# A change to a kernel

A Trainium2 kernel in raw Bass. Each change is traced through the code before it is run; then its result is given, and at the end why.

## The inputs

From the reference program:

~~~python
D_MODEL = 1024
BATCH = 1
SEQ = 256
DEPTH = 1
MEM_LEN = 256
HEAD_DIM = 64
MIX_WIDTH = D_MODEL
DA_WIDTH = MIX_WIDTH // 2
SB_WIDTH = MIX_WIDTH - DA_WIDTH
DA_HEADS = DA_WIDTH // (2 * HEAD_DIM)
DA_V = 2 * HEAD_DIM
SB_HEADS = SB_WIDTH // HEAD_DIM
DA_Q_COLS = DA_HEADS * 2 * HEAD_DIM
DA_K_COLS = DA_HEADS * 2 * HEAD_DIM
DA_V_COLS = DA_HEADS * DA_V
SB_COLS = SB_HEADS * HEAD_DIM
IN_COLS = DA_Q_COLS + DA_K_COLS + DA_V_COLS + 3 * SB_COLS
ROT_DIM = HEAD_DIM // 4
ROPE_THETA = 500000.0
X_HEADS = 4
X_HEAD_DIM = D_MODEL // X_HEADS
D_FF = 4 * D_MODEL
Q_BLOCK = 128
EPS = 1e-6
ROPE_THETA_2 = 10000.0
NORM_EPS = 1e-6
NEG = -1e30
NSA_HEADS = 12
NSA_KV_GROUPS = 3
NSA_HPG = NSA_HEADS // NSA_KV_GROUPS
CMP_BLOCK = 32
CMP_STRIDE = 16
CMP_HIDDEN = 256
SLC_BLOCK = 64
SLC_TOPK = 16
WIN_SIZE = 512
SLC_Q_BLOCK = 64
WIN_Q_BLOCK = 128
DIL_PAIRS = ((128, 1), (512, 4), (2048, 16))
DIL_GROUPS = len(DIL_PAIRS)
DIL_HPG = 4
DIL_HEADS = DIL_GROUPS * DIL_HPG
def setup_inputs(seed=0):
    out = dict(first_inputs(seed))
    for name, value in second_inputs(seed + 1).items():
        if name != "x":
            out[name + "_2"] = value
    return out
def setup_inputs(seed=0):
    import zlib
    import numpy as np
    out = dict(_drawn_inputs(seed))
    spreads = {}
    factors = {'lambda_k1': 3.127,
     'lambda_q2': 3.306,
     'g_subln': 4.834,
     'g_cross': 8.0,
     'g_mem': 8.0,
     'g_mlp': 3.211,
     'norm1_g_2': 7.557,
     'q_norm_a_2': 8.0,
     'k_norm_cmp_2': 8.0,
     'k_norm_slc_2': 8.0,
     'k_norm_win_2': 8.0,
     'cmp_k_pos_2': 5.913,
     'q_norm_b_2': 8.0,
     'k_norm_b_2': 8.0,
     'norm2_g_2': 8.825,
     'cmp_v_pos_2': 6.064}
    for name, (base, spread) in spreads.items():
        noise = np.random.default_rng([zlib.crc32(name.encode()), seed]).standard_normal(out[name].shape)
        drawn = base * np.exp(spread * noise) if base else spread * noise
        out[name] = __import__('jax').numpy.asarray(drawn.astype(out[name].dtype))
    for name, factor in factors.items():
        out[name] = (out[name] * factor).astype(out[name].dtype)
    return out
~~~

## The kernel

This version passes the check below. Parts that the changes do not touch are left out, as marked.

~~~python
import math
from contextlib import ExitStack
import numpy as np
import concourse.bass as bass
from concourse import mybir
D = 1024
S = 256
P = 128
NT = S // P
KT = D // P
HD = 64
EPS = 1e-6
NEG = -1e30
# ... lines 14 to 27 left out
C_CAUS, C_STR, C_DIL = 708, 836, 964
C_ALL = C_DIL + 3 * 384
def constants():
# ... lines 31 to 51 left out
    for g, (win, dil) in enumerate(DIL):
        for t in range(NT):
            d = (t * P + i)[:, None] - np.arange((t + 1) * P)[None, :]
            ok = (d >= 0) & (d % dil == 0) & (d <= win)
# ... lines 56 to 58 left out
def build(nc, a, out):
    f32, f32r, bf16, i32 = (mybir.dt.float32, mybir.dt.float32r, mybir.dt.bfloat16, mybir.dt.int32)
    ALU, ACT, AX = mybir.AluOpType, mybir.ActivationFunctionType, mybir.AxisListType
    ctx = ExitStack()
    with ctx:
# ... lines 64 to 72 left out
        xn = sb("xn", [P, NT, D])
# ... lines 74 to 78 left out
        idle_in = xn[:, 0, 0:P // 2].bitcast(bf16)
        AR = sb("arena", [P, 16712])
        ST = sb("small", [P, 1702])
# ... lines 82 to 125 left out
        sqb = xn[:, :, :].rearrange("p t c -> p (t c)")[:, 0:1536]
# ... lines 127 to 208 left out
        mx_done = sem("mx_done")
# ... lines 210 to 250 left out
        def row_strip(parts, x, k0, first=False, last=False, mode="acc"):
            strips.append(dict(mode=mode, w=D, x=x, k0=k0, first=first, last=last))
# ... lines 253 to 305 left out
        W1_PARTS = [(kT.rearrange("p (k n) -> p k n", n=256), "cmp_k_w1_2", 8, 6),
# ... lines 307 to 310 left out
                    (xn[:, 1, 512:1024].rearrange("p (k n) -> p k n", n=256), "cmp_v_w1_2", 14, 2)]
        half_of = {}
        for n, (_, _, s) in enumerate(halves):
            if s is not None:
# ... lines 315 to 363 left out
        units = []
        for t, hs in [(0, (0, 1)), (0, (2, 3)), (1, (0,)), (1, (1,)), (1, (2,)), (1, (3,))]:
            w = P * (t + 1)
            segs = []
            for c in range(2):
                for hh in hs:
                    r = slice(64 * c, 64 * c + 64)
                    segs.append(dict(
                        row=64 * c, qk=[(qaT[r, 256 * hh + P * t:256 * hh + P * t + P], kaT[r, 256 * hh:256 * hh + w])],
                        v=[u_va[:, k, P * hh:P * hh + P] for k in range(t + 1)], vw=P))
            units.append(dict(kind="diff", t=t, hs=hs, w=w, segs=segs, pr=pr1, mask=(w - P, maskb(C_CAUS, P))))
        U_X = len(units)
        for hh in range(4):
            qk = [[(qxT[:, 256 * k + P * t:256 * k + P * t + P], kmT[:, 256 * k:256 * k + 256])
                   for k in (2 * hh, 2 * hh + 1)] for t in range(NT)]
            units.append(dict(kind="cross", hs=(hh,), w=256, segs=[dict(qk=x) for x in qk], pr=pr1))
        U_A = len(units)
        for t in range(NT):
            w = P * (t + 1)
            n = 4 if t == 0 else 2
            for u in range(12 // n):
                hs = tuple(range(n * u, n * u + n, 2)) + tuple(range(n * u + 1, n * u + n, 2))
                segs = []
                for hh in hs:
                    r = slice(64 * (hh % 2), 64 * (hh % 2) + 64)
                    g = hh // 4
                    segs.append(dict(
# ... lines 391 to 393 left out
                units.append(dict(kind="dil", t=t, hs=hs, w=w, segs=segs, pr=pr2,
                                  mask=(0, maskb(C_DIL + 384 * (hs[0] // 4) + P * t, w))))
        U_N = len(units)
        for t in range(NT):
            w = P * (t + 1)
            for u, branches in [(u, (0, 1)) for u in range(6)] if t == 0 else [(u, (b,)) for u in range(6) for b in range(2)]:
                hs = (2 * u, 2 * u + 1)
                segs = []
                for hh in hs:
                    r = slice(64 * (hh % 2), 64 * (hh % 2) + 64)
                    g = hh // 4
                    for b in branches:
                        vcol, kc = (VS, VW)[b], 768 * b + 256 * g
                        segs.append(dict(
                            row=r.start, qk=[(qT[r, 256 * (hh // 2) + P * t:256 * (hh // 2) + P * t + P], kT[r, kc:kc + w])],
                            v=[u2[:, k, vcol + 64 * g:vcol + 64 * g + 64] for k in range(t + 1)], vw=64))
                units.append(dict(kind="nsa", t=t, hs=hs, w=w, segs=segs, pr=pr2, branches=branches,
                                  mask=(w - P, maskb(C_CAUS, P))))
        NU = len(units)
        for u in units:
            u["pv"] = u["segs"][:len(u["hs"])] if u["kind"] == "diff" else u["segs"]
            u["blocks"] = len(u["pv"]) * u["w"] // P
        dil_den, dil_nm = small(24), small(24)
        def den_of(n):
            u = units[n]
            if u["kind"] == "dil":
                b, k = 12 * u["t"] + u["hs"][0], len(u["segs"])
                return [x[:, b:b + k].rearrange("p (s r) -> p r s", r=2) for x in (dil_den, dil_nm)]
            k = len(u["segs"])
            return [x[:, 4 * n:4 * n + k].rearrange("p (r s) -> p r s", r=2) for x in (den, nmx)]
# ... lines 424 to 439 left out
        def scores_of(n):
            half = bank(4 - (4 if n >= U_A else 2) * (n % 2), 2).rearrange("p (r x) -> p r x", r=2)[:, :, 0:256]
            return half.rearrange("p r (s w) -> p r s w", w=units[n]["w"])
# ... lines 443 to 452 left out
        def fill_src(n):
            return h if n in GAINS else xn
# ... lines 455 to 459 left out
        def _(sp):
# ... lines 461 to 474 left out
            for n, (src, size, s) in enumerate(halves):
# ... lines 476 to 512 left out
                with nc.allow_non_contiguous_dma(reason="one factor per partition"):
# ... lines 514 to 521 left out
        def _(pool):
# ... lines 523 to 542 left out
            for s in range(NS):
# ... lines 544 to 546 left out
                if s == IN2 + 13:
                    pool.wait_ge(dl_weights, 1)
                    for t in range(NT):
# ... lines 550 to 554 left out
                        G.tensor_tensor(u2[:, t, 512:768], u2[:, t, 512:768], u2[:, t, 768:1024],
                                        ALU.add).then_inc(pool_step, 1)
                        pool.wait_ge(pool_step, 2 * t + 2)
                        G.tensor_tensor(xn[:, t, 768:1024], u2[:, t, 512:768], u2[:, t, 1024:1280],
                                        ALU.add).then_inc(dl_mixed, 1)
# ... lines 560 to 569 left out
                            d1 = min(d0 + size, c1)
                            x = nc.gpsimd.tensor_tensor(LO[s % 2][:, 2048 * q + d0:2048 * q + d1], RAW[n % 3][:, d0:d1],
                                                        HI[s % 2][:, 2048 * q + d0:2048 * q + d1].bitcast(f32),
                                                        ALU.subtract)
                        if i == len(parts) - 1:
                            x.then_inc(lo_done, 1)
        @block.scalar
        def _(act):
            chain = [0]
            def link(ins):
                chain[0] += 1
                ins.then_inc(act_step, 1)
                act.wait_ge(act_step, chain[0])
            def norm_stats(i, src):
                junk = AR[:, 4096:5120] if i == 0 else sq_junk
                for t in range(NT):
                    link(nc.scalar.activation(xn[:, t, :] if i == 1 else junk, src[:, t, :], ACT.Square,
                                              accum_out=ss_n[:, 2 * i + t:2 * i + t + 1]))
                c = slice(2 * i, 2 * i + 2)
                link(nc.scalar.activation(nr_n[:, c], ss_n[:, c], ACT.Ln, scale=1.0 / D, bias=eps))
                nc.scalar.activation(y0_n[:, c], nr_n[:, c], ACT.Exp, scale=-0.5).then_inc(norm_sq, 1)
            strip_n = [0]
            def hi(s, part=None):
                assert s == strip_n[0]
                strip_n[0] += part != 0
                for q, n in enumerate(half_of[s]):
                    if part is not None and q != part:
                        continue
                    if s >= 2:
                        weights_free(act, s - 2, q)
                    for i, (c0, c1) in enumerate(pieces(s, q, halves[n][1])):
                        if i == 0 and n == 2:
                            act.wait_ge(raw_part[2], 16)
                        else:
                            raw_wait(act, n)
                        nc.scalar.activation(HI[s % 2][:, 2048 * q + c0:2048 * q + c1], RAW[n % 3][:, c0:c1],
                                             ACT.Copy).then_inc(hi_done, 1)
            tb = [0]
            fill = [0]
            def fill_hi(b0=0, b1=4):
                buf, done = FILLS[fill[0]]
                act.wait_ge(strip_done, done)
                for b in range(b0, b1):
                    t, kh = b % 2, b // 2
                    if fill[0] in GAINS:
                        act.wait_ge(tb_gain, 4 * list(GAINS).index(fill[0]) + b + 1)
                    else:
                        act.wait_ge(tb_done, tb[0] + 1)
                    dst = fill_view(fill[0], 0)[:, 4 * kh:4 * kh + 4, :]
                    src = bank(tb_at(tb[0])).rearrange("p (k u) -> p k u", u=P)
                    nc.scalar.activation(dst[:, :, P * t:P * t + P], src, ACT.Copy).then_inc(tb_hi, 1)
                    tb[0] += 1
                fill[0] += b1 == 4
            def fill_hi_between(s, stats=lambda: None):
                fill_hi(0, 2)
                hi(s, 0)
                fill_hi(2, 4)
                stats()
                hi(s, 1)
            def row_stats(i, src, ready):
                act.wait_ge(src_ready, ready)
                norm_stats(i, src)
            def exps(n):
                u = units[n]
                dn, nm = den_of(n)
                act.wait_ge(mx_done, n + 1)
                if n >= 2:
                    act.wait_ge(tr_done, n - 1)
                last = len(u["segs"]) - 1
                sc, per = scores_of(n), (last + 1) // 2
                for i in range(last + 1):
                    c = slice(u["w"] * i, u["w"] * i + u["w"])
                    dst = u["pr"][n % 2][:, c]
# ... lines 643 to 648 stand in the diff
                        x.then_inc(ex_done, 1)
            act.wait_ge(rope_arg, 1)
            nc.scalar.activation(lame[:, 0:1], eps, ACT.Sin)
            def split(buf, src, k0):
                for k in range(k0, k0 + 4):
                    c = slice(S * k, S * k + S)
                    nc.scalar.activation(XH[buf][:, c], src[:, c], ACT.Copy,
                                         scale=gT[:, KT * buf + k:KT * buf + k + 1]).then_inc(split_hi, 1)
            act.wait_ge(gT_loaded, 16)
            act.wait_ge(xT_loaded[0], 16)
            split(0, xT, 0)
            def first_hi(n, i):
                if i == 0:
                    act.wait_ge(raw_part[n], 16)
                else:
                    raw_wait(act, n)
                nc.scalar.activation(HI[0][:, 2048 * n + 1024 * i:2048 * n + 1024 * i + 1024],
                                     RAW[n][:, 1024 * i:1024 * i + 1024], ACT.Copy).then_inc(hi_done, 1)
            first_hi(0, 1)
            act.wait_ge(xT_loaded[1], 16)
            split(0, xT, 4)
            first_hi(1, 0)
            first_hi(1, 1)
            strip_n[0] = 1
            hi(1, 0)
            act.wait_ge(rope_arg, 2)
            nc.scalar.activation(scs, ang, ACT.Sin).then_inc(rope_sin, 1)
            hi(1, 1)
            act.wait_ge(x_loaded, 16)
            norm_stats(0, h)
            hi(2)
            hi(3)
            act.wait_ge(memT_loaded, 16)
            split(1, memT, 0)
            split(1, memT, 4)
            hi(4, 0)
            act.wait_ge(mem_loaded, 16)
            norm_stats(1, memx)
            hi(4, 1)
            act.wait_ge(lam_arg, 1)
            nc.scalar.activation(lame, lams, ACT.Exp).then_inc(lam_exp, 1)
            tb[0] += 4
            hi(5)
            hi(6)
            hi(7)
            for n in range(U_X):
                exps(n)
                if n >= 4:
                    hi(8, n - 4)
            def sb_to_hi(half):
                act.wait_ge(z_pv, 2 * half + 2)
                nc.scalar.activation(sb_cols(XH, half), bank(2), ACT.Copy).then_inc(sb_hi, 1)
            def ya_to_hi(t):
                act.wait_ge(ya_done, t + 1)
                nc.scalar.activation(ya_cols(XH, t), ya_tile, ACT.Copy, scale=gsub).then_inc(ya_hi, 1)
            hi(9)
            for half in range(2):
                js = (2 * half, 2 * half + 1)
                if half == 1:
                    sb_to_hi(0)
                for j in js:
                    act.wait_ge(z_done, j + 1)
                    if j >= 2:
                        act.wait_ge(z_cum, j - 1)
                    link(nc.scalar.activation(wide(sbz[j % 2]), z_bank(j), ACT.Abs))
                if half == 1:
                    ya_to_hi(0)
                for j in js:
                    link(nc.scalar.activation(sbz[j % 2], sbz[j % 2], ACT.Exp, scale=-1.0))
                for j in js:
                    nc.scalar.activation(sbz[j % 2], sbz[j % 2], ACT.Ln, bias=1.0).then_inc(z_ln, 1)
                if half == 0:
                    act.wait_ge(sub_sq, 1)
                    link(nc.scalar.activation(y0_s, ss_s, ACT.Ln, scale=1.0 / P, bias=eps))
                if half == 0:
# ... lines 724 to 726 left out
                    nc.scalar.activation(y0_s, y0_s, ACT.Exp, scale=-0.5).then_inc(sub_y0, 1)
# ... lines 728 to 741 left out
            def cross_exps(n):
                act.wait_ge(mx_done, n + 1)
# ... lines 744 to 749 left out
            def cross_scale(n):
                act.wait_ge(xden_done, n - U_X + 1)
                for t in range(NT):
                    p = pr1[n % 2][:, 256 * t:256 * t + 256]
                    x = nc.scalar.activation(p, p, ACT.Copy, scale=den[:, 4 * n + t:4 * n + t + 1])
# ... lines 755 to 817 left out
            nc.scalar.activation(y0_n[:, 8:12], nr_n[:, 8:12], ACT.Exp, scale=-0.5).then_inc(norm_sq, 1)
# ... lines 819 to 821 left out
            for t in range(NT):
                nc.scalar.activation(h[:, t, :], hg[:, t, :], ACT.Copy,
                                     scale=rstd_n[:, 8 + t:9 + t]).then_inc(h_scaled, 1)
# ... lines 825 to 830 left out
            def head_roots(i, heads, n=1):
                act.wait_ge(hn_ss, i + 1)
                m = 2 * heads
                link(nc.scalar.activation(y0_h[:, 0:m], ss_h[:, 0:m], ACT.Ln, scale=1.0 / HD, bias=eps))
                nc.scalar.activation(y0_h[:, 0:m], y0_h[:, 0:m], ACT.Exp, scale=-0.5).then_inc(hn_y0, n)
            def u2_scaled(c, col=None):
# ... lines 837 to 839 left out
                col = U2_COLS[c] if col is None else col
                for t in range(NT):
                    x = nc.scalar.activation(u2[:, t, col:col + w], bank(b0 + t)[:, 0:w], ACT.Copy,
                                             scale=r45[:, t:t + 1])
# ... lines 844 to 859 left out
            nc.scalar.activation(hu, hu, ACT.Sigmoid, scale=2.0 * math.sqrt(2.0 / math.pi)).then_inc(ge_sig, 1)
# ... lines 861 to 864 left out
            link(nc.scalar.activation(y0_h[0:15, 0:3], ss_h[0:15, 0:3], ACT.Ln, scale=1.0 / HD, bias=eps[0:15, :]))
            nc.scalar.activation(y0_h[0:15, 0:3], y0_h[0:15, 0:3], ACT.Exp, scale=-0.5).then_inc(kc_y0, 1)
# ... lines 867 to 916 left out
        def _(dve):
# ... lines 918 to 930 left out
            def newton(r, ss, y0, width):
# ... lines 932 to 934 left out
                if n <= 3:
                    cols = [(m[:, i:i + 1], q[:, i:i + 1], r[:, i:i + 1], ss[:, i:i + 1], y0[:, i:i + 1])
                            for i in range(n)]
                    for mi, qi, ri, si, yi in cols:
                        V.tensor_scalar(mi, si, 1.0 / width, EPS, ALU.mult, ALU.add).then_inc(dve_step, 1)
                        V.tensor_scalar(qi, yi, yi, -0.5, ALU.mult, ALU.mult).then_inc(dve_step, 1)
                    chain[0] += 2 * n
                    for mi, qi, ri, si, yi in cols:
                        dve.wait_ge(dve_step, chain[0])
                        V.tensor_scalar(qi, qi, mi, 1.5, ALU.mult, ALU.add).then_inc(dve_step, 1)
# ... lines 945 to 951 left out
                V.tensor_scalar(m, ss, 1.0 / width, EPS, ALU.mult, ALU.add).then_inc(dve_step, 1)
# ... lines 953 to 955 left out
                link(V.scalar_tensor_tensor(r, q, 1.5, y0, ALU.add, ALU.mult))
# ... lines 957 to 987 left out
            def evac(s, dst, scale=None, rows=None, rb=False, rB=rB):
# ... lines 989 to 993 left out
                if rows is not None:
                    V.tensor_tensor(dst, src, bc(rows.unsqueeze(2), [P, NT, d["w"]]), ALU.mult).then_inc(evac_done, 1)
                elif rb:
                    V.scalar_tensor_tensor(dst.rearrange("p (c u) -> p c u", u=S),
                                           src.rearrange("p (c u) -> p c u", u=S), scale,
                                           bc(rB.unsqueeze(1), [P, 4, S]), ALU.mult, ALU.mult).then_inc(evac_done, 1)
                elif scale is None:
                    V.tensor_copy(dst, src).then_inc(evac_done, 1)
                else:
                    V.tensor_scalar(dst, src, scale, None, ALU.mult).then_inc(evac_done, 1)
# ... lines 1004 to 1012 left out
            def residual(s, scale=None):
                r = BANKED.index(s)
                for b in range(4):
                    t, c = b % 2, slice(512 * (b // 2), 512 * (b // 2) + 512)
                    bank_wait(r, b)
                    if scale is None:
                        x = V.tensor_tensor(h[:, t, c], h[:, t, c], bank(b), ALU.add)
                    else:
                        x = V.scalar_tensor_tensor(h[:, t, c], bank(b), rstd_n[:, 2 * scale + t:2 * scale + t + 1],
                                                   h[:, t, c], ALU.mult, ALU.add)
# ... lines 1023 to 1057 left out
            for sc in range(2):
                link(V.tensor_tensor(base[:, sc], bc(posf.unsqueeze(2), [P, NT, 8]),
                                     bc(inv_f.unsqueeze(1), [P, NT, 8]), ALU.mult))
                link(V.tensor_scalar(rn[:, 16 * sc:16 * sc + 16], rp[:, 16 * sc:16 * sc + 16],
                                     1.0 / (2 * math.pi), 0.25 * sc, ALU.mult, ALU.add))
            link(V.tensor_scalar(rn, rn, BIG, -BIG, ALU.add, ALU.add))
            cur = rp[:, 0:32]
            for piece in TWO_PI:
                link(V.scalar_tensor_tensor(ang, rn, -piece, cur, ALU.mult, ALU.add))
                cur = ang
            link(V.tensor_scalar(ang[:, 16:32], ang[:, 16:32], math.pi / 2, None, ALU.add))
            V.tensor_scalar(ang, ang, PI_LOW, -PI_LOW, ALU.min, ALU.max).then_inc(rope_arg, 1)
            def lo_part(s, q, i):
                c0 = 2048 * q + 1024 * i
                n = 2 * s + q
                if (s, q, i) == (0, 0, 0):
                    dve.wait_ge(hi_first, 1)
                else:
                    dve.wait_ge(hi_done, HI_COUNT[s, q, min(i, len(pieces(s, q, 2)) - 1)])
                V.tensor_tensor(LO[s % 2][:, c0:c0 + 1024], RAW[n % 3][:, 1024 * i:1024 * i + 1024],
                                HI[s % 2][:, c0:c0 + 1024].bitcast(f32), ALU.subtract).then_inc(lo_first, 1)
            dve.wait_ge(raw_part[0], 16)
            V.tensor_copy(HI[0][:, 0:1024], RAW[0][:, 0:1024]).then_inc(hi_first, 1)
            dve.wait_ge(xT_loaded[0], 16)
            split_x(0, xT, 0, 4)
            signal(norm_used, 2)
            lo_part(0, 0, 0)
            lo_part(0, 0, 1)
            dve.wait_ge(xT_loaded[1], 16)
            split_x(0, xT, 4, 8)
            lo_part(0, 1, 0)
            lo_part(0, 1, 1)
            lo_part(1, 0, 1)
            row_scale(0)
            lo_part(2, 0, 1)
            evac(0, u_qa, rows=rstd_n[:, 0:2])
            evac(1, u_ka, rows=rstd_n[:, 0:2])
            lo_part(2, 1, 1)
            def rope1(u):
                v = u.rearrange("p t (m c) -> p t m c", c=HD)
                x1, x2 = v[:, :, :, 0:8], v[:, :, :, 8:16]
                tmp = [rp[:, 128 * i:128 * i + 128].rearrange("p (t m f) -> p t m f", t=NT, m=8) for i in range(4)]
                sc = scs.rearrange("p (s t f) -> p s t f", s=2, t=NT)
                sn = bc(sc[:, 0].unsqueeze(2), [P, NT, 8, 8])
                cs = bc(sc[:, 1].unsqueeze(2), [P, NT, 8, 8])
                link(V.tensor_tensor(tmp[0], x1, cs, ALU.mult))
                link(V.tensor_tensor(tmp[1], x2, sn, ALU.mult))
                link(V.tensor_tensor(tmp[2], x2, cs, ALU.mult))
                link(V.tensor_tensor(tmp[3], x1, sn, ALU.mult))
                link(V.tensor_tensor(x1, tmp[0], tmp[1], ALU.subtract))
                V.tensor_tensor(x2, tmp[2], tmp[3], ALU.add).then_inc(qk_ready, 1)
            dve.wait_ge(rope_sin, 1)
            rope1(u_qa)
            evac(2, u_va, rows=rstd_n[:, 0:2])
            dve.wait_ge(cst_loaded, 16)
            rstd_diagonal(0)
            dve.wait_ge(qk_ready, 1)
            rope1(u_ka)
            dve.wait_ge(lam_loaded, 4 * 16)
            link(V.tensor_tensor(lamp, lamv[:, 0:128], lamv[:, 128:256], ALU.mult))
            V.tensor_reduce(lams, lamp.rearrange("p (a c) -> p a c", a=2), AX.X, ALU.add).then_inc(lam_arg, 1)
            take_rstd(bank(6))
            evac(3, qsT, 0.125, rb=True)
            for x, dst, scale in ((0, qaT, 0.125), (1, kaT, 1.0)):
                for b in range(2):
                    tb_take(lambda src: V.tensor_scalar(dst[:, 512 * b:512 * b + 512], src, scale, None, ALU.mult))
            dve.wait_ge(msk_loaded, 16)
            V.tensor_copy(mbf[:, P:], msk).then_inc(masks_ready, 1)
            V.tensor_copy(identb, ident).then_inc(masks_ready, 1)
            dve.wait_ge(memT_loaded, 16)
            split_x(1, memT, 0, 4)
            evac(4, ksT, 1.0, rb=True)
            row_scale(1)
            split_x(1, memT, 4, 8)
            broadcast_rstd(1, bank(7), rBm)
            evac(5, u_vs, rows=rstd_n[:, 0:2])
            def unit_loop(n0, n1, post, hook, early=lambda i: None):
                for i in range(n0, n1 + 2):
# ... lines 1136 to 1142 stand in the diff
                            combine(i - 1, u)
                        early(i)
                        dve.wait_ge(tr_done, i)
                        if i - 1 >= 2:
                            dve.wait_ge(pv_done, i - 2)
                        c = slice(0, P * u["blocks"])
                        V.tensor_copy(u["pr"][2 + (i - 1) % 2][:, c], bank(6)[:, c]).then_inc(pt_done, 1)
                    if i - 2 >= n0:
                        dve.wait_ge(pv_done, i - 1)
                        post(i - 2, units[i - 2])
                    hook(i)
            def combine(n, u):
                dve.wait_ge(ex_done, n + 1)
                nh, w = len(u["hs"]), u["w"]
                dn = den_of(n)[0]
                p = u["pr"][n % 2]
                link(V.reciprocal(coef[:, 0:nh], dn[:, 1]))
                for s in range(nh):
                    V.tensor_scalar(coef[:, 2 + s:3 + s], coef[:, s:s + 1], nlam, dn[:, 0, s:s + 1],
                                    ALU.mult, ALU.mult).then_inc(dve_step, 1)
                chain[0] += nh
                dve.wait_ge(dve_step, chain[0])
                for s in range(nh):
                    p0, p1 = p[:, w * s:w * s + w], scores_of(n)[:, 1, s, :]
                    x = V.scalar_tensor_tensor(p0, p1, coef[:, 2 + s:3 + s], p0, ALU.mult, ALU.add)
                x.then_inc(diff_done, 1)
                dve.wait_ge(diff_done, n + 1)
            def post_diff(n, u):
                nh = len(u["hs"])
                dn = den_of(n)[0]
                link(V.reciprocal(dn[:, 1], dn[:, 0]))
                y = xn[:, u["t"], P * u["hs"][0]:P * u["hs"][0] + P * nh].rearrange("p (h d) -> p h d", d=P)
                V.tensor_tensor(y, bank(7)[:, 0:P * nh].rearrange("p (h d) -> p h d", d=P),
                                bc(dn[:, 1].unsqueeze(2), [P, nh, P]), ALU.mult).then_inc(ya_part, 1)
                dve.wait_ge(ya_part, n + 1)
                for s in range(nh):
                    c = 512 * u["t"] + P * (u["hs"][0] + s)
                    x = V.scalar_tensor_tensor(sq1[:, c:c + P], bank(7)[:, P * s:P * s + P], dn[:, 1, s:s + 1],
                                               y[:, s], ALU.mult, ALU.mult)
                x.then_inc(post_done, 1)
                dve.wait_ge(post_done, n + 1)
            def early_diff(i):
                if i == 2:
                    V.tensor_copy(tri2, cst[:, C_TRI:C_TRI + 256]).then_inc(tri_ready, 1)
                    evac(6, kmT[:, 0:1024], 1.0, rb=True, rB=rBm)
            def hook_diff(i):
                if i == 7:
                    evac(7, kmT[:, 1024:2048], 1.0, rb=True, rB=rBm)
            dve.wait_ge(misc_loaded, 11 * 16)
            link(V.tensor_scalar(gsub, gsub, 1.0 - LAM_INIT, None, ALU.mult))
            dve.wait_ge(lam_exp, 1)
            link(V.tensor_tensor(nlam, lame[:, 1:2], lame[:, 0:1], ALU.subtract))
            link(V.tensor_scalar(nlam, nlam, -LAM_INIT, None, ALU.add))
            unit_loop(0, U_X, post_diff, hook_diff, early_diff)
            ya = xn[:, :, 0:512]
            V.tensor_reduce(ss_s, sq1.rearrange("p (s c) -> p s c", c=P), AX.X, ALU.add).then_inc(sub_sq, 1)
            def sub_norm():
                dve.wait_ge(sub_y0, 1)
                newton(rs_s, ss_s, y0_s, P)
                yv = ya.rearrange("p t (h c) -> p t h c", c=P)
                rv = rs_s.rearrange("p (t h) -> p t h", t=NT)
                V.tensor_tensor(yv, yv, bc(rv.unsqueeze(3), [P, NT, 4, P]), ALU.mult).then_inc(ya_ready, 1)
            def ya_to_lo(t):
                dve.wait_ge(ya_hi, t + 1)
                V.scalar_tensor_tensor(ya_cols(XL, t), ya_tile, gsub, ya_cols(XH, t).bitcast(f32),
                                       ALU.mult, ALU.subtract).then_inc(ya_lo, 1)
            def sb_to_lo(half):
                dve.wait_ge(sb_hi, half + 1)
                V.tensor_tensor(sb_cols(XL, half), bank(2), sb_cols(XH, half).bitcast(f32),
                                ALU.subtract).then_inc(sb_lo, 1)
            for half in range(2):
                if half == 1:
                    sb_to_lo(0)
                    ya_to_lo(0)
                for j in (2 * half, 2 * half + 1):
                    dve.wait_ge(z_ln, j + 1)
                    V.scalar_tensor_tensor(wide(sbz[j % 2]), z_bank(j), 0.0, wide(sbz[j % 2]),
                                           ALU.max, ALU.add).then_inc(z_sp, 1)
# ... lines 1221 to 1237 left out
            def cross_max(n):
                dve.wait_ge(sc_done, n + 1)
                V.tensor_reduce(nmx[:, 4 * n:4 * n + 2], cross_scores(n), AX.X, ALU.max, negate=True).then_inc(mx_done, 1)
# ... lines 1241 to 1274 left out
            def activate(j, a0, abuf, i=None):
                def at(count, per_turn):
                    return count if i is None else i * per_turn + count
                n = a0 + j + 1
                dve.wait_ge(up_taken, at(n, 2))
                V.tensor_tensor(up_out(j), up_out(j), up_rows(act_c), ALU.add).then_inc(up_sum, 1)
# ... lines 1281 to 1313 left out
            for t in range(NT):
                V.tensor_scalar(m4[:, t:t + 1], ss_n[:, 8 + t:9 + t], 1.0 / D, EPS, ALU.mult, ALU.add).then_inc(dve_step, 1)
# ... lines 1316 to 1321 left out
            for t in range(NT):
                V.tensor_scalar(v5[:, t:t + 1], ss_n[:, 10 + t:11 + t], 1.0 / D, t_nr2[:, t:t + 1],
                                ALU.mult, ALU.add).then_inc(hg_var, 1)
# ... lines 1325 to 1331 left out
            for mi, qi, yi, ri in cols:
                V.tensor_scalar(qi, qi, mi, 1.5, ALU.mult, ALU.add).then_inc(dve_step, 1)
# ... lines 1334 to 1341 left out
            def head_norm(i, col, heads, outs):
# ... lines 1343 to 1351 left out
                V.tensor_reduce(ss_h[:, 0:2 * heads], sqb[:, 0:n].rearrange("p (s c) -> p s c", c=HD),
                                AX.X, ALU.add).then_inc(hn_ss, 1)
# ... lines 1354 to 1358 left out
                link(V.tensor_tensor(va, va, vb, ALU.add))
# ... lines 1360 to 1370 left out
            def key_norms():
# ... lines 1372 to 1385 left out
                V.tensor_reduce(ss_h[:, 0:12], vb.rearrange("p (s c) -> p s c", c=HD), AX.X, ALU.add).then_inc(hn_ss, 2)
# ... lines 1387 to 1394 left out
                link(V.tensor_tensor(va, va, vb.rearrange("p (a c) -> p a c", c=384), ALU.add))
# ... lines 1396 to 1440 left out
            V.tensor_tensor(hx4, src[:, :, 16:112].rearrange("p h (v m) -> p h v m", v=2),
                            bc(p4.unsqueeze(3), [P, 2, 2, 48]), ALU.add).then_inc(tb_evac, 1)
# ... lines 1443 to 1445 left out
            V.scalar_tensor_tensor(hu, hu, 1.0, hx, ALU.add, ALU.mult).then_inc(ge_arg, 1)
# ... lines 1447 to 1463 left out
            V.tensor_reduce(ss_h[0:15, 0:3], ksq.rearrange("p (g c) -> p g c", g=3), AX.X, ALU.add).then_inc(kc_ss, 1)
# ... lines 1465 to 1471 left out
            link(V.tensor_tensor(kva, kva, kvb, ALU.add))
# ... lines 1473 to 1494 left out
            tb_take(lambda src: V.tensor_tensor(
                s4, src[:, 0:384].rearrange("p (t m c) -> p t m c", t=NT, m=12)[:, :, :, 0:15],
                bc(cma.unsqueeze(2), [P, NT, 12, CMP_N]), ALU.add))
            link(V.tensor_reduce(smax, s3, AX.X, ALU.max))
# ... lines 1499 to 1502 left out
            link(V.tensor_reduce(cden, s3, AX.X, ALU.add))
# ... lines 1504 to 1517 left out
            for b in range(3):
                t, c = divmod(512 * b, 768)
                if c + 512 <= 768:
                    tb_take(lambda src: V.tensor_copy(xn[:, t, c:c + 512], src))
                else:
                    dve.wait_ge(tb_done, tb[0] + 1)
                    src = bank(tb_at(tb[0]))
                    link(V.tensor_copy(xn[:, t, c:768], src[:, 0:768 - c]))
                    V.tensor_copy(xn[:, t + 1, 0:c + 512 - 768], src[:, 768 - c:512]).then_inc(tb_evac, 1)
# ... lines 1527 to 1530 left out
            def post_nsa(n, u):
                if n == NU - 2:
                    fill_lo_block(0)
                k = len(u["segs"])
                nb = len(u["branches"])
                t, h0, b0 = u["t"], u["hs"][0], u["branches"][0]
                link(V.reciprocal(coef[:, 0:k].rearrange("p (r s) -> p r s", r=2), den_of(n)[0]))
# ... lines 1538 to 1545 left out
                y = xn[:, t, 64 * h0:64 * h0 + 128].rearrange("p (m c) -> p m c", c=64)
                for b in range(nb):
                    link(V.tensor_tensor(y, y, wv[:, :, b], ALU.add))
            def post_dil(n, u):
                k = len(u["segs"])
# ... lines 1551 to 1567 left out
            def dilation_max():
                dve.wait_ge(dl_ln, 1)
                link(V.tensor_tensor(dl[1], dl[0], dil_nm, ALU.subtract))
                link(V.tensor_reduce(d8v[0], lse.rearrange("p t g i -> p t i g"), AX.X, ALU.max))
                V.tensor_tensor(lse, lse, bc(d8v[0].unsqueeze(2), [P, NT, 3, 4]), ALU.subtract).then_inc(dl_arg, 1)
            def dilation_weights():
                dve.wait_ge(dl_exp, 1)
                link(V.tensor_reduce(d8v[1], lse.rearrange("p t g i -> p t i g"), AX.X, ALU.add))
# ... lines 1576 to 1596 left out
            unit_loop(U_A, NU, lambda n, u: (post_nsa if u["kind"] == "nsa" else post_dil)(n, u), hook2, early2)
# ... lines 1598 to 1601 left out
            for b in range(4):
# ... lines 1603 to 1608 left out
                V.tensor_tensor(xn[:, t, c], bank(b), gb, ALU.add).then_inc(xn_ready, 1)
# ... lines 1610 to 1619 left out
        def _(pe):
# ... lines 1621 to 1652 left out
            def strip(s, first=0, last=None, fill_waits={}, i=None, evac_wait=True):
                def at(count, per_turn):
                    return count if i is None else i * per_turn + count
                steps = steps_of(s)
                last = len(steps) if last is None else last
# ... lines 1658 to 1661 left out
                if first == 0:
# ... lines 1663 to 1677 left out
                for n_step, (o, k) in enumerate(steps[first:last]):
                    if n_step in fill_waits:
                        pe.wait_ge(tb_evac, fill_waits[n_step])
                    if first + n_step == (len(steps) // 2 if s in HALVED else 2 if m in ("acc", "down", "mixed") else 4):
# ... lines 1682 to 1692 left out
                                 k == 0, k == KT - 1)
                    elif m == "T":
                        c = 2048 * (k // 4) + w * (k % 4) + P * o
                        dst = PS[:, 512 * b0 + S * o:512 * b0 + S * o + S]
                        x = three(dst, xh[:, S * k:S * k + S], xl[:, S * k:S * k + S],
                                  hi_[:, c:c + P], lo_[:, c:c + P], k == 0 and o % 2 == 0, k == KT - 1, True)
                    else:
                        t, n = o % 2, o // 2
                        c = 1024 * k + 512 * n
                        x0 = S * (d["k0"] + k) + P * t
                        b = o
                        start, stop = d["first"] and k == 0, d["last"] and k == 3
                        if m == "mixed":
                            start, stop = k == 2, k in (1, 3)
                            b = yb_bank(o) if k >= 2 else o
                        x = three(bank(b), xh[:, x0:x0 + P], xl[:, x0:x0 + P],
                                  hi_[:, c:c + 512], lo_[:, c:c + 512], start, stop, False)
                        if d["last"] and k == 3 and o < 3:
                            x.then_inc(bank_done, 1)
                    if s in HALVED and first + n_step == len(steps) // 2 - 1:
                        x.then_inc(half_done, 1)
                if last == len(steps):
                    x.then_inc(strip_done, 1)
            def tb_bank():
                n = tb[0]
                if n >= 4:
                    pe.wait_ge(tb_evac, n - 3)
                tb[0] += 1
                return bank(tb_at(n))
            def fill_block(b):
                t, kh = b % 2, b // 2
                pe.wait_ge(xn_ready, 4 * fills[0] + b + 1)
                dst, src = tb_bank(), fill_src(fills[0])
                for q in range(4):
                    c = P * (4 * kh + q)
                    last = T.transpose(dst[:, P * q:P * q + P], src[:, t, c:c + P], ident)
                last.then_inc(tb_done, 1)
                fills[0] += b == 3
            def fill(k, posts={}):
                for b in range(4):
                    if b in posts:
                        pe.wait_ge(post_done, posts[b])
                    fill_block(b)
            def last_strip(s):
                strip(s, 0, 8)
                fill_block(0)
                strip(s, 8, 12)
                fill_block(1)
                strip(s, 12)
            def filled_strip(s):
                blocks = 8 if strips[s]["mode"] in ("T", "up") else 4
                fill_block(2)
                strip(s, 0, blocks, {0: tb[0] - (1 if blocks == 8 else 2)}, evac_wait=False)
                fill_block(3)
                if blocks == 8:
                    strip(s, 8, None, {8: tb[0]})
                else:
                    strip(s, 4, None, {0: tb[0] - 2, 4: tb[0] - 1, 8: tb[0]})
            def broadcast_rstd(dst):
                bcasts[0] += 1
                pe.wait_ge(diag_ready, 2 * bcasts[0])
                T.matmul(dst[:, 0:S], negones, diag, start=True, stop=True).then_inc(rb_done, 1)
            def head_T(src, n_pairs):
                for b in range(n_pairs // 2):
                    dst = tb_bank()
                    for q in range(4):
                        pair, t = 2 * b + q // 2, q % 2
                        last = T.transpose(dst[:, P * q:P * q + P], src(pair, t), ident)
                    last.then_inc(tb_done, 1)
            def unit_loop(n0, n1, hook):
                for i in range(n0, n1 + 2):
                    if i < n1:
                        u = units[i]
# ... lines 1766 to 1772 stand in the diff
                                T.matmul(sc[:, r, :, c:c + wide], identb, m.unsqueeze(1).broadcast_to([P, per, wide]),
                                         start=True, stop=False, skip_group_check=True)
                        for k in range(per):
# ... lines 1776 to 1782 stand in the diff
                    hook(i)
                    if n0 <= i - 1 < n1:
                        if units[i - 1]["kind"] == "diff":
                            pe.wait_ge(diff_done, i)
                        else:
                            pe.wait_ge(ex_done, i)
                        if i - 1 >= 1:
                            pe.wait_ge(pt_done, i - 1)
                        for q in range(units[i - 1]["blocks"]):
                            last = T.transpose(bank(6)[:, P * q:P * q + P],
                                               units[i - 1]["pr"][(i - 1) % 2][:, P * q:P * q + P], ident)
                        last.then_inc(tr_done, 1)
                    if i - 2 >= n0:
                        n = i - 2
                        u = units[n]
                        pe.wait_ge(pt_done, n + 1)
                        if n >= 1 and n < NU - 1:
                            pe.wait_ge(post_done, n)
                        pt = u["pr"][2 + n % 2]
                        nk = u["w"] // P
                        for si, sg in enumerate(u["pv"]):
                            for k in range(nk):
                                c = u["w"] * si + P * k
                                last = T.matmul(values_of(n)[:, sg["vw"] * si:sg["vw"] * si + sg["vw"]],
                                                pt[:, c:c + P], sg["v"][k], start=k == 0, stop=k == nk - 1)
                        last.then_inc(pv_done, 1)
            def mlp_products(s0, s1):
                filled_strip(s0)
                strip(s0 + 1)
                strip(s0 + 2)
                with pe.Fori(0, MLP_TURNS) as i:
                    for s in range(s0 + 3, s0 + 7):
                        strip(s, i=i)
                ups[0] += 2 * (MLP_TURNS - 1)
                a_n[0] += 2 * (MLP_TURNS - 1)
                if s1 == NS:
                    strip(s1 - 1)
                    return
                pe.wait_ge(a_lo, 8)
                last_strip(s1 - 1)
            def first_strip():
                d, hi_, lo_, xh, xl = strips[0], HI[0], LO[0], XH[0], XL[0]
                xs = {"h": xh, "l": xl}
                ws = {"h": hi_, "l": lo_}
                order = [("hh", 0), ("lh", 0), ("hh", 2), ("lh", 2), ("hl", 0), ("hl", 2),
                         ("hh", 4), ("lh", 4), ("hh", 6), ("lh", 6), ("hl", 4), ("hl", 6)]
                for (x, w), k0 in order:
                    if w == "h" and k0 == 0:
                        pe.wait_ge(hi_first, 1)
                    elif w == "h":
                        pe.wait_ge(hi_done, k0 // 2)
                    else:
                        pe.wait_ge(lo_first, 1 + k0 // 2)
                    pe.wait_ge(split_hi if x == "h" else split_lo, k0 + 2)
                    for k in (k0, k0 + 1):
                        for o in range(NT):
                            last = T.matmul(bank(d["pair"] + o), xs[x][:, S * k + P * o:S * k + P * o + P],
                                            ws[w][:, 512 * k:512 * k + 512], start=x + w == "hh" and k == 0,
                                            stop=x + w == "hl" and k == 7, skip_group_check=True)
                last.then_inc(strip_done, 1)
            pe.wait_ge(idle_ready, 1)
            keep_busy(7, 44)
            first_strip()
            strip(1)
            strip(2)
            strip(3, 0, 16)
            pe.wait_ge(cst_loaded, 16)
            broadcast_rstd(bank(6))
            strip(3, 16)
            pe.wait_ge(rb_taken, 1)
            pe.wait_ge(qk_ready, 2)
            for u in (u_qa, u_ka):
# ... lines 1855 to 1915 left out
            for half in range(2):
# ... lines 1917 to 1922 left out
                else:
                    pe.wait_ge(ya_ready, 1)
                    for t in range(NT):
# ... lines 1926 to 1928 left out
                        for q in range(4):
                            last = T.transpose(ya_tile[:, q, :], xn[:, t, P * q:P * q + P], ident)
# ... lines 1931 to 1946 left out
            def cross_products(n):
                pe.wait_ge(ex_done, n - 1)
                for t, sg in enumerate(units[n]["segs"]):
# ... lines 1950 to 2137 left out
def kernel(**inputs):
# ... lines 2139 to 2144 left out
    for name in _INS:
        v = _np.ascontiguousarray(inputs[name])
        arrays[f"in_{name}"] = v
        aps[name] = nc.dram_tensor(f"in_{name}", v.shape, _mybir.dt.from_np(v.dtype), kind="ExternalInput").ap()
    for name in ("x", "mem"):
        v = _np.asarray(inputs[name])[0].T.reshape(KT, P, S).transpose(1, 0, 2).reshape(P, KT * S)
        arrays[f"in_{name}T"] = _np.ascontiguousarray(v)
        aps[f"{name}T"] = nc.dram_tensor(f"in_{name}T", v.shape, _mybir.dt.float32, kind="ExternalInput").ap()
# ... lines 2153 to 2157 left out
    aps["gT"] = nc.dram_tensor("in_gT", v.shape, _mybir.dt.float32, kind="ExternalInput").ap()
# ... lines 2159 to 2161 left out
    aps["gx"] = nc.dram_tensor("in_gx", v.shape, _mybir.dt.float32, kind="ExternalInput").ap()
    arrays["in_cst"] = constants()
    aps["cst"] = nc.dram_tensor("in_cst", arrays["in_cst"].shape, _mybir.dt.float32, kind="ExternalInput").ap()
    out = nc.dram_tensor("out", (1, S, D), _mybir.dt.float32, kind="ExternalOutput").ap()
# ... lines 2166 to 2168 left out
~~~

## The check

Each version is built for the chip and then run in the instruction-level simulator with its race detector on. The run must end, and the outputs must be finite and agree with the reference within bounds. A version can fail by a data race, a semaphore race, a deadlock, NaN or inf, wrong values, a read of memory that it has not written, or a refusal by the build. The simulator fills memory that was never written with NaN and refuses most reads of bytes that still belong to an earlier tile.

## Change 1, to the kernel above

~~~diff
--- before.py
+++ after.py
@@ -643,6 +643,7 @@
                     if u["kind"] == "diff" and i // per == 1:
                         dst = sc[:, 1, i % per, :]
                     x = nc.scalar.activation(dst, sc[:, i // per, i % per, :], ACT.Exp,
+                                             scale=-1.0 if u["kind"] == "dil" else 1.0,
                                              bias=nm[:, i // per, i % per:i % per + 1],
                                              accum_out=dn[:, i // per, i % per:i % per + 1])
                     if i == last:
@@ -1136,7 +1137,16 @@
                     if i < n1:
                         u = units[i]
                         dve.wait_ge(sc_done, i + 1)
-                        V.tensor_reduce(den_of(i)[1], scores_of(i), AX.X, ALU.max, negate=True).then_inc(mx_done, 1)
+                        if u["kind"] == "dil":
+                            per = len(u["segs"]) // 2
+                            for r in range(2):
+                                for k in range(per):
+                                    sc = scores_of(i)[:, r, k, :]
+                                    x = V.tensor_tensor_reduce(sc, sc, u["mask"][1], -1.0, 1e30, ALU.add, ALU.min,
+                                                               den_of(i)[1][:, r, k:k + 1])
+                            x.then_inc(mx_done, 1)
+                        else:
+                            V.tensor_reduce(den_of(i)[1], scores_of(i), AX.X, ALU.max, negate=True).then_inc(mx_done, 1)
                     if n0 <= i - 1 < n1:
                         u = units[i - 1]
                         if u["kind"] == "diff":
@@ -1766,7 +1776,7 @@
                         if i >= 2:
                             pe.wait_ge(ex_done, i - 1)
                         sc, per, mask = scores_of(i), len(u["segs"]) // 2, u["mask"]
-                        if mask is not None:
+                        if mask is not None and u["kind"] != "dil":
                             c, m = mask
                             wide = m.shape[1]
                             for r in range(2):
@@ -1776,7 +1786,7 @@
                             for r in range(2):
                                 qk = u["segs"][per * r + k]["qk"]
                                 for x, (q, kk) in enumerate(qk):
-                                    first = mask is None and k == 0 and x == 0
+                                    first = (mask is None or u["kind"] == "dil") and k == 0 and x == 0
                                     last = T.matmul(sc[:, r, k, :], q, kk, start=first, stop=x == len(qk) - 1,
                                                     skip_group_check=True)
                         last.then_inc(sc_done, 1)
~~~

### Trace

1. The hunks, in order.
 - `exps`: gives the ACT Exp a scale of -1.0 for "dil" units and 1.0 for the others. It reads the score banks and `nm`, and writes `pr2` slots and `dn`.
 - DVE `unit_loop`: for "dil", one `tensor_tensor_reduce` per segment replaces the single `tensor_reduce`. It reads scores (PSUM) and the mask (`u["mask"][1]`), writes the scores in place and one column of `dil_nm`. `mx_done` rises on the last one only.
 - PE `unit_loop`: no identity-times-mask matmul for "dil".
 - PE `unit_loop`: `first` becomes true for "dil" at k == 0, x == 0.

2. Algebra, hunks 1 and 2. The arguments are out=sc, in0=sc, in1=mask, -1.0, 1e30, ADD, MIN, accumulator column. With -1.0 as the scale and 1e30 as the starting value, the output is -(s+m) and the accumulator is min(1e30, min of -(s+m)) = -max(s+m). ACT then forms exp(-1.0 * (-(s+m)) - max) = exp(s+m-max), the old value. The old code had `negate=True` on a max, so `nm` keeps its sign. At a masked place s + (-1e30) rounds to -1e30, is stored as about 1e30, and Exp of about -1e30 gives 0. Each query row has its diagonal allowed (`d >= 0`, d % dil == 0 at d = 0), so the minimum is a real score and the start 1e30 never wins. No overflow: 1e30 is far below the fp32 limit. The Trainium skill does not give the positional order of this builder, but every argument fits its place in this reading.

3. Does the scale reach other kinds? The diff units call the same `exps` in `for n in range(U_X)`, get 1.0, and their in-place write into `sc[:, 1, ...]` is unchanged. Nsa units get 1.0 and keep their PE mask. Cross units use `cross_exps`. Dil units get -1.0, matching the negated banks. The ACT lines that call `exps` for dil are left out, but `mx_done`/`ex_done` are counted per unit there as before.

4. Shapes and columns. U_A = 6 + 4 = 10. First dil unit: i = 10, t = 0, w = 128, n = 4, hs = (0,2,1,3), per = 2. `scores_of(10)` is bank(4, 2), r picks bank 4 or 5, and k picks columns 0:128 or 128:256. The slice `[:, r, k, :]` is [128, 128], and the mask is `maskb(C_DIL + 0, 128)`, [128, 128]. The column `den_of(10)[1][:, r, k:k+1]` comes from "p (s r) -> p r s": r=0,k=1 is column 2, head 2, and segment per*r+k = 1 is head 2. Middle unit: t = 0 has 3 units, so i = 13 is t = 1, w = 256, n = 2, hs = (0,1), per = 1, banks 0 and 1; the mask is 256 wide starting at C_DIL+128. Last: i = 18, hs = (10,11), g = 2, mask at C_DIL+768+128, width 256, ending at C_DIL+1152 = C_ALL. In every unit all heads share hs[0]//4, so one mask serves each segment. Columns for t = 1 begin at 12 and end at 24, the size of `small(24)`.

5. Written bits, hunks 3 and 4. The mask matmul used to clear each bank and write all its used columns. Now for i = 10: k=0,r=0 starts in bank 4, and k=0,r=1 starts in bank 5. Then k=1 in each comes with start=False. Could k=1 accumulate onto stale data? The Trainium skill's PSUM page says a `first_mm` clears the bits of the whole 2 KiB bank on the quadrants written, and a matmul without it overwrites where the bit is clear. Output is 128 query rows, so all four quadrants are cleared. Columns 128:256 are not touched in between, hence overwritten. MATMULs complete in program order. Strip mode "T" in this file uses the same device with `o % 2 == 0`. For w = 256, per = 1 and only the starting matmul exists. Lines 391 to 393 hold the dil operands; if a segment had two products, x == 1 would accumulate onto a set bit, also right.

6. Row tiles. r=0 segments (even heads, rows 0-63) and r=1 segments (odd heads, rows 64-127) may run together in the array, with or without the full-height identity matmul before them. They write different banks, 4 and 5, so no two row tiles share a bank. hs puts even heads first in both shapes, which keeps this true.

7. Score bank reuse. DVE now writes the banks. Before: `dve.wait_ge(sc_done, i + 1)` puts it after the unit's last matmul. After: ACT waits `mx_done, n + 1` before Exp. PE rewrites these banks at i+2 behind `pe.wait_ge(ex_done, i + 1)` in that trip's numbering (`ex_done, i - 1` with i two higher), which follows ACT and so DVE. Units i-1 and i+1 use the other pair; transposes use bank 6. DVE works in banks 4,5 while PE fills 0,1 and the reverse, so no collision.

8. One increment for up to four instructions: does ACT see the first three finished? VectorE's queue is strict FIFO, so the increment on the last of the four covers the three before it, and the accumulator read belongs to its own instruction. `combine` also places `diff_done` on its last write only, with PE then reading all of them. The four touch disjoint score columns and disjoint `dil_nm` columns, so none reads another's output. `mx_done` still rises by one per unit: 19 after i = 18, which is what `exps(18)` asks.

9. The mask as a DVE operand. It is the bf16 `mbf`, written by DVE's `V.tensor_copy(mbf[:, P:], msk).then_inc(masks_ready, 1)`. Is this same-engine read after write ordered? The copy lies dozens of DVE instructions and many waits earlier. Diff-unit mask matmuls read `mbf` too, and DVE has waited on `sc_done` of those, though the PE line that waits `masks_ready` is left out. Lifetime: the old PE code read these same bytes at the same units, and DVE reads them after `sc_done` of that unit. An overwrite gated upon PE's dil mask read would be the exposure; nsa masks at C_CAUS still sit in the same tile, and no printed line reuses it.

10. Operand rules. in0 is the only PSUM tensor; the mask is in SBUF, so the limit of one PSUM input holds. The PSUM output is fp32 and in place, same access pattern; PSUM rules out the 2-port mode, so there is no split order. The accumulator is fp32 in SBUF. Only one SBUF tensor input, thus no differing quadrants. Mixed fp32 and bf16 inputs are converted to fp32.

11. Readers of `dil_nm`. `dilation_max` subtracts it after `dl_ln`, far later, and ln(den) + max keeps its meaning. `dilation_lse` uses the denominator, whose value is unchanged.

12. Weighing. No wait was removed, and counts agree. The riskiest new access is the in-place DVE write of the score banks between PE and ACT; `dve.wait_ge(sc_done, i + 1)` and `act.wait_ge(mx_done, n + 1)` close it. The remaining doubt lies in the builder's reading of `tensor_tensor_reduce` and the unseen lines. The forecast is that the version passes.

Verdict before the run: it passes the check (chance of passing: 83 in 100).

### Result

The version passed the check.

## Why change 1 passed

A near version read memory that it had not written, or went out of bounds:

~~~text
RuntimeError: Attempt to read data for sbuf tensor small (id: 22) accessed memory that's uninitialized
~~~

From that version to this one:

~~~diff
--- before.py
+++ after.py
@@ -644,4 +644,5 @@
                         dst = sc[:, 1, i % per, :]
                     x = nc.scalar.activation(dst, sc[:, i // per, i % per, :], ACT.Exp,
+                                             scale=-1.0 if u["kind"] == "dil" else 1.0,
                                              bias=nm[:, i // per, i % per:i % per + 1],
                                              accum_out=dn[:, i // per, i % per:i % per + 1])
@@ -1137,5 +1138,14 @@
                         u = units[i]
                         dve.wait_ge(sc_done, i + 1)
-                        V.tensor_tensor_reduce(scores_of(i)[:,0,0,:],scores_of(i)[:,0,0,:],xn[:,0,0:units[i]["w"]],1.0,0.0,ALU.add,ALU.max,den_of(i)[1][:,0,0:1]).then_inc(mx_done, 1)
+                        if u["kind"] == "dil":
+                            per = len(u["segs"]) // 2
+                            for r in range(2):
+                                for k in range(per):
+                                    sc = scores_of(i)[:, r, k, :]
+                                    x = V.tensor_tensor_reduce(sc, sc, u["mask"][1], -1.0, 1e30, ALU.add, ALU.min,
+                                                               den_of(i)[1][:, r, k:k + 1])
+                            x.then_inc(mx_done, 1)
+                        else:
+                            V.tensor_reduce(den_of(i)[1], scores_of(i), AX.X, ALU.max, negate=True).then_inc(mx_done, 1)
                     if n0 <= i - 1 < n1:
                         u = units[i - 1]
@@ -1767,5 +1777,5 @@
                             pe.wait_ge(ex_done, i - 1)
                         sc, per, mask = scores_of(i), len(u["segs"]) // 2, u["mask"]
-                        if mask is not None:
+                        if mask is not None and u["kind"] != "dil":
                             c, m = mask
                             wide = m.shape[1]
@@ -1777,5 +1787,5 @@
                                 qk = u["segs"][per * r + k]["qk"]
                                 for x, (q, kk) in enumerate(qk):
-                                    first = mask is None and k == 0 and x == 0
+                                    first = (mask is None or u["kind"] == "dil") and k == 0 and x == 0
                                     last = T.matmul(sc[:, r, k, :], q, kk, start=first, stop=x == len(qk) - 1,
                                                     skip_group_check=True)
~~~

The easiest place to break was the per-segment maximum. `exps` reads one bias column per segment, `nm[:, i // per, i % per:i % per + 1]`, so every column must be written. The old `tensor_reduce` over `scores_of(i)` wrote all of them at once, while `tensor_tensor_reduce` writes one. The loops over `r` and `k`, with output `den_of(i)[1][:, r, k:k + 1]`, cover all four columns for a t = 0 dil unit and both for a t = 1 unit. The `else` branch keeps the whole reduce for diff and nsa units.

The near version wrote only `den_of(i)[1][:,0,0:1]` for every unit. Unit 0 has four segments, so three columns of `nmx` stayed unwritten. The message names `small`; the read is likely the bias of the second Exp in `exps(0)`, since the message does not name the pair.

The algebra also holds, by the code: the banks hold -(s+m), the minimum is -max(s+m), and `scale=-1.0` restores the sign. Dropping the mask matmul is sound by the PSUM page's rule: a matmul that starts a group clears the written bits of its bank on the quadrants it writes. The `k == 0` product of each `r` does this in its own bank, so the `k == 1` product overwrites its untouched columns.

The trace in hindsight. The forecast was right. Step 4 decided coverage of the bias columns: for i = 10, `r=0,k=1 is column 2, head 2` recounts correctly, and t = 1 columns end at 24. Step 2 settled the sign and step 5 the written bits. Step 2 guessed the positional order of `tensor_tensor_reduce`; the pass supports that reading. Step 9 took the mask to lie in `mbf`, though the definition of `maskb` is left out. Steps 3 and 11 leaned on the unseen ACT calls for dil units and on `dilation_lse`; the run shows no fault there in the simulator. A chip run is not run.

To carry over. When a per-segment reduce with an accumulator column replaces one reduce over a whole unit, count the columns written against those the later bias reads, for every kind of unit. If the mask matmul goes too, check which remaining matmul starts each bank.
